# Moving the recurrent-branch evacuation of the input projection to the Scalar engine, with new gate banks and reordered vector work around it

A Trainium2 kernel in raw Bass, reviewed for correctness before it was run.

## The reference

~~~python
import math
import jax, jax.numpy as jnp
from jax import lax
import numpy as np
D_MODEL = 1024
BATCH = 1
SEQ = 256
DEPTH = 2
DEC_BATCH = 8
DEC_SEQ = 1
PAST_LEN = 2048
PAGE_SIZE = 128
POOL_WIDTH = D_MODEL // 2
LRU_WIDTH = D_MODEL - POOL_WIDTH
MIX_WIDTH = POOL_WIDTH + LRU_WIDTH
IN_WIDTH = POOL_WIDTH + 2 * LRU_WIDTH
POOL_WINDOWS = (2, 4, 8, 16)
N_POOL_GROUPS = len(POOL_WINDOWS)
POOL_GROUP_DIM = POOL_WIDTH // N_POOL_GROUPS
POOL_BUF = max(POOL_WINDOWS) - 1
N_LRU_HEADS = 8
LRU_HEAD_DIM = LRU_WIDTH // N_LRU_HEADS
CONV_WIDTH = 4
LRU_C = 8.0
D_FF = 128 * int(round(8 * D_MODEL / 3 / 128))
N_MOD = 9
ALPHA = (2 * DEPTH) ** 0.25
BETA = (8 * DEPTH) ** -0.25
LN_EPS = 1e-5
kernel_name = "hybrid_pool_rglru_macaron_deepnorm_step"
def layer_norm(x, g, b):
    xf = x.astype(jnp.float32)
    mu = jnp.mean(xf, -1, keepdims=True)
    var = jnp.mean(jnp.square(xf - mu), -1, keepdims=True)
    y = (xf - mu) * lax.rsqrt(var + LN_EPS)
    return (y * g.astype(jnp.float32) + b.astype(jnp.float32)).astype(x.dtype)
def modulate(x, shift, scale):
    return x * (1.0 + scale[:, None, :]) + shift[:, None, :]
def swiglu(h, w_gu, w_down):
    gu = jnp.einsum('bld,df->blf', h, w_gu)
    g, u = jnp.split(gu, 2, axis=-1)
    return jnp.einsum('blf,fd->bld', jax.nn.silu(g) * u, w_down)
def pool_mixer(u, buf, pos0, w_pool, pool_scale):
    B, L, _ = u.shape
    z = jnp.concatenate([buf.astype(u.dtype), u], axis=1)
    cs = jnp.cumsum(z.astype(jnp.float32), axis=1)
    cs = jnp.pad(cs, ((0, 0), (1, 0), (0, 0)))
    end = cs[:, POOL_BUF + 1:]
    pos = pos0 + jnp.arange(L)
    means = []
    for g, w in enumerate(POOL_WINDOWS):
        sl = slice(g * POOL_GROUP_DIM, (g + 1) * POOL_GROUP_DIM)
        start = cs[:, POOL_BUF + 1 - w: POOL_BUF + 1 - w + L, sl]
        cnt = jnp.minimum(pos + 1, w).astype(jnp.float32)[None, :, None]
        means.append((end[..., sl] - start) / cnt)
    pooled = jnp.concatenate(means, axis=-1).astype(u.dtype) - u
    pooled = pooled.reshape(B, L, N_POOL_GROUPS, POOL_GROUP_DIM)
    y = jnp.einsum('blgc,gcd->blgd', pooled, w_pool).reshape(B, L, POOL_WIDTH)
    return y * pool_scale, z[:, -POOL_BUF:]
def causal_conv(v, buf, conv_w, conv_b):
    L = v.shape[1]
    z = jnp.concatenate([buf.astype(v.dtype), v], axis=1)
    y = conv_b + sum(z[:, k:k + L] * conv_w[k] for k in range(CONV_WIDTH))
    return y, z[:, -(CONV_WIDTH - 1):]
def rglru(xc, h0, w_a, b_a, w_x, b_x, lam):
    B, L, _ = xc.shape
    xh = xc.reshape(B, L, N_LRU_HEADS, LRU_HEAD_DIM)
    r = jax.nn.sigmoid(jnp.einsum('blhi,hij->blhj', xh, w_a).reshape(B, L, LRU_WIDTH) + b_a)
    i = jax.nn.sigmoid(jnp.einsum('blhi,hij->blhj', xh, w_x).reshape(B, L, LRU_WIDTH) + b_x)
    log_a = -LRU_C * r.astype(jnp.float32) * jax.nn.softplus(-lam.astype(jnp.float32))
    a = jnp.exp(log_a)
    mult = jnp.sqrt(-jnp.expm1(2.0 * log_a))
    bx = mult * (i * xc).astype(jnp.float32)
    def step(h, inp):
        a_t, b_t = inp
        h = a_t * h + b_t
        return h, h
    hT, hs = lax.scan(step, h0.astype(jnp.float32), (jnp.swapaxes(a, 0, 1), jnp.swapaxes(bx, 0, 1)))
    return jnp.swapaxes(hs, 0, 1).astype(xc.dtype), hT.astype(h0.dtype)
def layer(x, c, st_pool, st_conv, st_h, pos0,
          w_ada, b_ada, ffn1_wgu, ffn1_wdown, w_in, w_out, w_pool, pool_scale,
          conv_w, conv_b, w_rg_a, b_rg_a, w_rg_x, b_rg_x, lru_lambda,
          ffn2_wgu, ffn2_wdown, ln_g, ln_b):
    B = x.shape[0]
    mod = (jax.nn.silu(c) @ w_ada + b_ada).reshape(B, N_MOD, D_MODEL)
    s1, sc1, g1, s2, sc2, g2, s3, sc3, g3 = [mod[:, k] for k in range(N_MOD)]
    h = modulate(x, s1, sc1)
    x = layer_norm(ALPHA * x + 0.5 * (1.0 + g1)[:, None] * swiglu(h, ffn1_wgu, ffn1_wdown), ln_g[0], ln_b[0])
    h = modulate(x, s2, sc2)
    proj = jnp.einsum('bld,de->ble', h, w_in)
    u_pool = proj[..., :POOL_WIDTH]
    u_lru = proj[..., POOL_WIDTH:POOL_WIDTH + LRU_WIDTH]
    u_gate = proj[..., POOL_WIDTH + LRU_WIDTH:]
    y_pool, new_pool = pool_mixer(u_pool, st_pool, pos0, w_pool, pool_scale)
    xc, new_conv = causal_conv(u_lru, st_conv, conv_w, conv_b)
    y_lru, new_h = rglru(xc, st_h, w_rg_a, b_rg_a, w_rg_x, b_rg_x, lru_lambda)
    y_lru = y_lru * jax.nn.gelu(u_gate)
    mix = jnp.einsum('ble,ed->bld', jnp.concatenate([y_pool, y_lru], axis=-1), w_out)
    x = layer_norm(ALPHA * x + (1.0 + g2)[:, None] * mix, ln_g[1], ln_b[1])
    h = modulate(x, s3, sc3)
    x = layer_norm(ALPHA * x + 0.5 * (1.0 + g3)[:, None] * swiglu(h, ffn2_wgu, ffn2_wdown), ln_g[2], ln_b[2])
    return x, new_pool, new_conv, new_h
def setup_inputs(seed: int = 0) -> dict:
    key = jax.random.key(seed)
    ks = jax.random.split(key, 32)
    f32 = jnp.float32
    n = lambda k, s, sc: jax.random.normal(k, s, f32) * sc
    u = jax.random.uniform(ks[20], (DEPTH, LRU_WIDTH), f32, 0.9, 0.999)
    s = u ** (1.0 / LRU_C)
    lam = jnp.log(s) - jnp.log1p(-s)
    return {
        "x_prompt": n(ks[0], (BATCH, SEQ, D_MODEL), 1.0),
        "x_sample": n(ks[1], (DEC_BATCH, DEC_SEQ, D_MODEL), 1.0),
        "state_pool": n(ks[2], (DEPTH, DEC_BATCH, POOL_BUF, POOL_WIDTH), 1.0),
        "state_conv": n(ks[3], (DEPTH, DEC_BATCH, CONV_WIDTH - 1, LRU_WIDTH), 1.0),
        "state_rglru": n(ks[4], (DEPTH, DEC_BATCH, LRU_WIDTH), 0.5),
        "c_prompt": n(ks[5], (BATCH, D_MODEL), 1.0),
        "c_sample": n(ks[6], (DEC_BATCH, D_MODEL), 1.0),
        "w_ada": n(ks[7], (DEPTH, D_MODEL, N_MOD * D_MODEL), 0.1 * D_MODEL ** -0.5),
        "b_ada": n(ks[8], (DEPTH, N_MOD * D_MODEL), 0.01),
        "ffn1_wgu": n(ks[9], (DEPTH, D_MODEL, 2 * D_FF), D_MODEL ** -0.5),
        "ffn1_wdown": n(ks[10], (DEPTH, D_FF, D_MODEL), BETA * D_FF ** -0.5),
        "w_in": n(ks[11], (DEPTH, D_MODEL, IN_WIDTH), D_MODEL ** -0.5),
        "w_out": n(ks[12], (DEPTH, MIX_WIDTH, D_MODEL), BETA * MIX_WIDTH ** -0.5),
        "w_pool": n(ks[13], (DEPTH, N_POOL_GROUPS, POOL_GROUP_DIM, POOL_GROUP_DIM), POOL_GROUP_DIM ** -0.5),
        "pool_scale": 1.0 + n(ks[14], (DEPTH, POOL_WIDTH), 0.1),
        "conv_w": n(ks[15], (DEPTH, CONV_WIDTH, LRU_WIDTH), CONV_WIDTH ** -0.5),
        "conv_b": n(ks[16], (DEPTH, LRU_WIDTH), 0.01),
        "w_rg_a": n(ks[17], (DEPTH, N_LRU_HEADS, LRU_HEAD_DIM, LRU_HEAD_DIM), LRU_HEAD_DIM ** -0.5),
        "b_rg_a": n(ks[18], (DEPTH, LRU_WIDTH), 0.01),
        "w_rg_x": n(ks[19], (DEPTH, N_LRU_HEADS, LRU_HEAD_DIM, LRU_HEAD_DIM), LRU_HEAD_DIM ** -0.5),
        "b_rg_x": n(ks[21], (DEPTH, LRU_WIDTH), 0.01),
        "lru_lambda": lam,
        "ffn2_wgu": n(ks[22], (DEPTH, D_MODEL, 2 * D_FF), D_MODEL ** -0.5),
        "ffn2_wdown": n(ks[23], (DEPTH, D_FF, D_MODEL), BETA * D_FF ** -0.5),
        "ln_g": 1.0 + n(ks[24], (DEPTH, 3, D_MODEL), 0.02),
        "ln_b": n(ks[25], (DEPTH, 3, D_MODEL), 0.02),
    }
def reference(x_prompt, x_sample, state_pool, state_conv, state_rglru, c_prompt, c_sample,
              w_ada, b_ada, ffn1_wgu, ffn1_wdown, w_in, w_out, w_pool, pool_scale,
              conv_w, conv_b, w_rg_a, b_rg_a, w_rg_x, b_rg_x, lru_lambda,
              ffn2_wgu, ffn2_wdown, ln_g, ln_b):
    bp = x_prompt.shape[0]
    dt = x_prompt.dtype
    zero_pool = jnp.zeros((bp, POOL_BUF, POOL_WIDTH), dt)
    zero_conv = jnp.zeros((bp, CONV_WIDTH - 1, LRU_WIDTH), dt)
    zero_h = jnp.zeros((bp, LRU_WIDTH), dt)
    xp, xs = x_prompt, x_sample
    pool_p, conv_p, h_p, pool_s, conv_s, h_s = [], [], [], [], [], []
    for l in range(DEPTH):
        wl = (w_ada[l], b_ada[l], ffn1_wgu[l], ffn1_wdown[l], w_in[l], w_out[l], w_pool[l], pool_scale[l],
              conv_w[l], conv_b[l], w_rg_a[l], b_rg_a[l], w_rg_x[l], b_rg_x[l], lru_lambda[l],
              ffn2_wgu[l], ffn2_wdown[l], ln_g[l], ln_b[l])
        xp, npool, nconv, nh = layer(xp, c_prompt, zero_pool, zero_conv, zero_h, 0, *wl)
        pool_p.append(npool); conv_p.append(nconv); h_p.append(nh)
        xs, npool, nconv, nh = layer(xs, c_sample, state_pool[l], state_conv[l], state_rglru[l], PAST_LEN, *wl)
        pool_s.append(npool); conv_s.append(nconv); h_s.append(nh)
    return (xp, xs,
            jnp.stack(pool_p), jnp.stack(conv_p), jnp.stack(h_p),
            jnp.stack(pool_s), jnp.stack(conv_s), jnp.stack(h_s))
_drawn_inputs = setup_inputs
def setup_inputs(seed=0):
    import zlib
    import numpy as np
    out = dict(_drawn_inputs(seed))
    spreads = {}
    factors = {'b_rg_a': 26.194, 'b_rg_x': 8.0}
    for name, (base, spread) in spreads.items():
        noise = np.random.default_rng([zlib.crc32(name.encode()), seed]).standard_normal(out[name].shape)
        drawn = base * np.exp(spread * noise) if base else spread * noise
        out[name] = __import__('jax').numpy.asarray(drawn.astype(out[name].dtype))
    for name, factor in factors.items():
        out[name] = (out[name] * factor).astype(out[name].dtype)
    return out
~~~

## The kernel before

This version passed the check below.

Parts that the change does not touch are left out, as marked.

~~~python
from contextlib import ExitStack
import concourse.bass as bass
from concourse import mybir
from concourse.alu_op_type import AluOpType as ALU
ACT = mybir.ActivationFunctionType
F32 = mybir.dt.float32
F32R = mybir.dt.float32r
AX_X = mybir.AxisListType.X
P = 128
SLOTS = 3
ADA_SLOTS = 4
WINDOWS = (2, 4, 8, 16)
VECTOR_STEPS = 176
class Own:
    def __init__(self, eng, sem):
        self.eng, self.sem, self.base, self.n = eng, sem, 0, 0
    def did(self, ins):
        ins.then_inc(self.sem, 1)
        self.n += 1
    def wait(self):
        self.eng.wait_ge(self.sem, self.base + self.n)
    def then(self, ins):
        self.did(ins)
        self.wait()
def trunk(nc: bass.Bass, x_prompt, x_sample, state_pool, state_conv, state_rglru, c_prompt, c_sample,
          w_ada, b_ada, ffn1_wgu, ffn1_wdown, w_in, w_out, w_pool, pool_scale, conv_w, conv_b,
          w_rg_a, b_rg_a, w_rg_x, b_rg_x, lru_lambda, ffn2_wgu, ffn2_wdown, ln_g, ln_b,
          y_prompt, y_sample, pool_prompt, conv_prompt, h_prompt, pool_sample, conv_sample, h_sample):
    DEPTH, D, _ = w_in.shape
    TP = x_prompt.shape[1]
    B = x_sample.shape[0]
    T = TP + B
    DT = D // P
    FT = ffn1_wdown.shape[1] // P
    WT = pool_scale.shape[1] // P
    BUF = state_pool.shape[2]
    CW = conv_w.shape[1]
    NMOD = w_ada.shape[2] // D
    HD = w_rg_a.shape[2]
    C = 1 + B
    ALPHA = (2 * DEPTH) ** 0.25
    EPS = 1e-5 / ALPHA ** 2
    LRU_C = 8.0
    assert (TP, DT, FT, WT, CW, HD, BUF) == (256, 8, 21, 4, 4, 64, 15)
    UP_UNITS, DOWN_UNITS, IN_UNITS, OUT_UNITS = FT, 12, 6, 6
    UNITS = 2 * (UP_UNITS + DOWN_UNITS) + IN_UNITS + OUT_UNITS
    UP = (0, UP_UNITS + DOWN_UNITS + IN_UNITS + OUT_UNITS)
    DOWN = (UP[0] + UP_UNITS, UP[1] + UP_UNITS)
    IN = DOWN[0] + DOWN_UNITS
    OUT = IN + IN_UNITS
    ROUNDS = UNITS // SLOTS
    assert UNITS % SLOTS == 0
    OUT_PLAN = [(0, 2, 0), (2, 3, 0), (5, 3, 0), (5, 3, 1), (2, 3, 1), (0, 2, 1)]
    S1, SC1, G1, S2, SC2, G2, S3, SC3, G3 = range(NMOD)
    CHUNKS = 4
    HALVES = 2
    PIECES = 4
    N_PARAM = 17
    with ExitStack() as ctx:
        def sb(name, shape, dt=F32, c=ctx):
            return c.enter_context(nc.sbuf_tensor(name, shape, dt))
        def sem(name):
            return ctx.enter_context(nc.semaphore(name))
# ... lines 64 to 74 left out
        with ExitStack() as c2:
            win_a = sb("win_a", [P, WT, BUF + T], c=c2)
            win_b = sb("win_b", [P, WT, BUF + T], c=c2)
            up = sb("up", [P, WT, BUF + T], c=c2)
            ul = sb("ul", [P, WT, CW - 1 + T], c=c2)
            xc = sb("xc", [P, WT, T], c=c2)
            rg = sb("rg", [P, WT, T], c=c2)
# ... lines 82 to 112 left out
        pT = sb("pT", [P, NMOD * DT + 6 * DT])
        qT = sb("qT", [P, 9 * WT])
        sp = sb("sp", [P, 10, WT])
        us = sb("us", [P, WT, B, BUF + 1])
        uls = sb("uls", [P, WT, B, CW])
        prod = sb("prod", [P, WT, B, CW])
        small = sb("small", [P, WT, B])
        h0 = sb("h0", [P, WT, B])
        wp = sb("wp", [P, WT, P])
        wg = sb("wg", [P, 2, WT, P])
        bank = [ctx.enter_context(nc.psum_tensor(f"bank{i}", [P, 512], F32)) for i in range(8)]
        ADA_PART = (6, 7)
        ADA_OUT = [(6, 6)] * NMOD
        ADA_OUT[S1], ADA_OUT[SC1] = (3, 3), (6, 5)
        MEAN, VAR = 4, 5
        GATE_BANKS = (4, 5, 0, 1, 4, 5, 0, 1)
        bias_mod = pT[:, 0:NMOD * DT].rearrange("p (v m) -> p v m", v=NMOD)
        ln_gT = pT[:, NMOD * DT:NMOD * DT + 3 * DT].rearrange("p (v m) -> p v m", v=3)
        ln_bT = pT[:, NMOD * DT + 3 * DT:NMOD * DT + 6 * DT].rearrange("p (v m) -> p v m", v=3)
        pscT, cbT, baT, bxT, lamT = (qT[:, WT * i:WT * (i + 1)] for i in (0, 5, 6, 7, 8))
        cwT = qT[:, WT:5 * WT].rearrange("p (k m) -> p k m", k=CW)
        c8, nc8 = sp[:, 0], sp[:, 1]
        x_landed = sem("x_landed")
        c_landed = sem("c_landed")
        param_landed = sem("param_landed")
        w_landed = [sem(f"w_landed{i}") for i in range(SLOTS)]
        ada_landed = [sem(f"ada_landed{i}") for i in range(ADA_SLOTS)]
        stored = sem("stored")
        y_stored = sem("y_stored")
        consts = sem("consts")
        lo_split = sem("lo_split")
        units_done = sem("units_done")
        gate_read = sem("gate_read")
        up_read = sem("up_read")
# ... lines 147 to 156 left out
        mod_out = sem("mod_out")
        half_out = sem("half_out")
        mod_read = sem("mod_read")
        prep_out = sem("prep_out")
        prep_read = sem("prep_read")
        sums_ready = sem("sums_ready")
        stat_out = sem("stat_out")
        centred = sem("centred")
        squared = sem("squared")
        std_ready = sem("std_ready")
        normed = sem("normed")
        x_scaled = sem("x_scaled")
        x_ready = sem("x_ready")
        coef_ready = sem("coef_ready")
        sample_full = sem("sample_full")
        in_read = sem("in_read")
        gates_read = sem("gates_read")
        gelu_done = sem("gelu_done")
        xc_ready = sem("xc_ready")
        gate_mm = sem("gate_mm")
        sig_done = sem("sig_done")
        pooled_ready = sem("pooled_ready")
        pool_mm = sem("pool_mm")
        ypool_done = sem("ypool_done")
        decay_done = sem("decay_done")
        ratio_ready = sem("ratio_ready")
        root_done = sem("root_done")
        ylru_done = sem("ylru_done")
        scan_done = sem("scan_done")
        out_read = sem("out_read")
        rows_out = sem("rows_out")
# ... lines 188 to 206 left out
        def _(sync):
            with sync.Fori(0, DEPTH) as l:
                def slot_free(unit):
                    sync.wait_ge(lo_split, l * UNITS + unit + 1)
                def load_unit(unit, slot, halves):
                    slot_free(unit)
                    for dst, src in halves:
                        sync.dma_start(dst, src).then_inc(w_landed[slot], 16)
                def tiles(slot, c):
                    return raw[:, slot].rearrange("p (k c) -> p k c", c=c)
# ... lines 217 to 219 left out
                def load_down(f, pair, third, unit):
                    dst, src = tiles(third, 2 * P), down_view[f][l, third, pair]
                    load_unit(unit, third, [(dst[:, 0:4], src[:, 0:4]), (dst[:, 4:7], src[:, 4:7])])
                def load_ada(v, chunks=range(CHUNKS)):
                    for c in chunks:
# ... lines 225 to 275 left out
        def _(pool):
# ... lines 277 to 293 left out
            with pool.Fori(0, DEPTH) as l:
                def load(dst, src):
                    pool.dma_start(dst, src).then_inc(param_landed, 16)
                lw = lambda a: a[l].rearrange("(r c) -> r c", c=P)
                nb, nl = NMOD * DT, 3 * DT
# ... lines 299 to 309 left out
                for k, a in enumerate((w_rg_a, w_rg_x)):
                    for e in range(2):
                        heads = a[l].rearrange("(m e) i j -> e i m j", e=2)[e]
                        load(wg[HD * e:HD * (e + 1), k, :, HD * e:HD * (e + 1)], heads)
                pool.dma_start(pool_sample[l, :, 0:BUF - 1], state_pool[l, :, 1:BUF]).then_inc(stored, 16)
                pool.dma_start(conv_sample[l, :, 0:CW - 2], state_conv[l, :, 1:CW - 1]).then_inc(stored, 16)
                for i, (g, b) in enumerate(((last_ln[:, 0], last_ln[:, 1]), (ln_gT[:, 0], ln_bT[:, 0]),
                                            (ln_gT[:, 1], ln_bT[:, 1]))):
# ... lines 318 to 327 left out
                for dst, a, b in ((pool_prompt[l, 0], 0, BUF), (pool_sample[l, :, BUF - 1], BUF, BUF + B),
                                  (conv_prompt[l, 0], 32, 32 + CW - 1),
                                  (conv_sample[l, :, CW - 2], 32 + CW - 1, 32 + CW - 1 + B),
                                  (h_prompt[l], 64, 65), (h_sample[l], 65, 65 + B)):
                    pool.dma_start(dst, s_rows[a:b, :]).then_inc(stored, 16)
                pool.wait_ge(stored, (l + 1) * (8 * 16))
        @block.tensor
        def _(pe):
# ... lines 336 to 352 left out
            def layer(l):
                def unit_ready(unit):
                    pe.wait_ge(lo_split, l * UNITS + unit + (1 + SLOTS))
                def product(out, hi, lo, r_hi, r_lo, start, stop, done=None):
                    pe.matmul(out, hi, r_hi, start=start, stop=False)
# ... lines 358 to 420 left out
                def down_pair(f, pair, gate):
                    for third in range(3):
# ... lines 423 to 427 left out
                        for i in range(2):
                            for k in range(7):
                                mm = product(bank[2 * (pair % 2) + i][:, 0:T], *weight(third, 2 * k + i),
                                             h_hi[:, 7 * third + k], h_lo[:, 7 * third + k],
                                             third == 0 and k == 0, third == 2 and k == 6)
                        mm.then_inc(units_done, 1)
                        if pair == 0 and third == 0:
                            ada_turn(gate, 0)
                            ada_turn(gate, 1)
                def feed_forward(f, vectors):
                    with pe.Fori(0, UP_UNITS // SLOTS) as r:
                        for j in range(SLOTS):
# ... lines 440 to 446 left out
                            if j == 0:
                                pe.wait_ge(up_read, turn)
                                for k in range(DT):
# ... lines 450 to 452 left out
                                    product(bank[2 * j + 1][:, 0:T], *weight(j, DT + k), m_hi[:, k], m_lo[:, k],
                                            k == 0, k == DT - 1, units_done)
                                continue
                            for k in range(DT):
# ... lines 457 to 459 left out
                            for k in range(DT):
                                product(bank[2 * j + 1][:, 0:T], *weight(j, DT + k), m_hi[:, k], m_lo[:, k],
                                        k == 0, k == DT - 1, units_done)
                    if f == 0:
                        ada_part(vectors[0], 0)
# ... lines 465 to 470 left out
                ada_part(SC1, 0)
                pe.wait_ge(param_landed, (l + 1) * (16 * N_PARAM))
                for m in range(WT):
                    transpose_rows(bank[0][:, m * 120:(m + 1) * 120], s_rows[0:B * BUF, m * P:(m + 1) * P])
                for m in range(WT):
                    transpose_rows(bank[1][:, m * 32:(m + 1) * 32], r_rows[:, m * P:(m + 1) * P])
                transpose_rows(bank[1][:, 128:248], p_rows[0:120, :])
                transpose_rows(bank[1][:, 248:284], q_rows[0:36, :]).then_inc(prep_out, 1)
                ada_turn(SC1, 0)
                ada_part(SC1, 1)
                ada_turn(SC1, 1)
                feed_forward(0, [G1, S2])
                norm_beside(0, SC2, G2)
                def recurrence_gates():
                    pe.wait_ge(xc_ready, l + 1)
                    pe.wait_ge(in_read, l * 4 + 4)
                    for i, b in enumerate(GATE_BANKS):
                        if i >= 4:
                            pe.wait_ge(sig_done, l * (2 * WT) + i - 3)
                        pe.matmul(bank[b][:, 0:T], wg[:, i // WT, i % WT, :], xc[:, i % WT, :],
                                  start=True, stop=True).then_inc(gate_mm, 1)
                for u in range(IN_UNITS):
                    if u == 1:
                        ada_turn(G2, 0)
                        ada_turn(G2, 1)
                    if u == 5:
                        recurrence_gates()
                        pe.wait_ge(sig_done, l * (2 * WT) + 6)
                    unit_ready(IN + u)
                    if u == 3:
                        pe.wait_ge(in_read, l * 4 + 1)
                    steps = [(i, k) for i in range(2) for k in range(DT)]
                    if u == 0:
                        steps.sort(key=lambda step: step[1])
                    for i, k in steps:
                        if u == 0 and i == 0:
                            inputs_ready(DT, k)
                        mm = product(bank[2 * (u % 3) + i][:, 0:T], *weight(u % SLOTS, 2 * k + i),
                                     m_hi[:, k], m_lo[:, k], k == 0, k == DT - 1)
                    mm.then_inc(units_done, 1)
                pe.wait_ge(pooled_ready, l + 1)
                pe.wait_ge(sig_done, (l + 1) * (2 * WT))
                for g in range(WT):
                    if g == 2:
                        pe.wait_ge(gates_read, l * 2 + 1)
                    pe.matmul(bank[g][:, 0:T], wp[:, g, :], z[:, g, :], start=True, stop=True)\
                      .then_inc(pool_mm, 1)
                ada_part(S3, 0)
                ada_part(S3, 1)
                pe.wait_ge(ypool_done, l * WT + WT)
                pe.wait_ge(gates_read, l * 2 + 2)
                for i, (m0, n, kh) in enumerate(OUT_PLAN):
                    unit_ready(OUT + i)
                    if i == 1:
                        ada_turn(S3, 0)
                        ada_turn(S3, 1)
                    if i == 2:
                        pe.wait_ge(mod_read, l * NMOD + (S3 + 2))
                    if i % 3 == 0:
                        inputs_ready(2 * DT, kh)
                    for m in range(n):
                        for k in range(4):
                            mm = product(bank[m0 + m][:, 0:T], *weight(i % SLOTS, k * n + m),
                                         m_hi[:, 4 * kh + k], m_lo[:, 4 * kh + k],
                                         kh == 0 and k == 0, kh == 1 and k == 3)
                    mm.then_inc(units_done, 1)
                pe.wait_ge(out_read, l * 3 + 1)
                norm_beside(1, SC3, G3)
# ... lines 539 to 552 left out
        def _(act):
# ... lines 554 to 559 left out
            def layer(l):
                def split(unit, rounds, slot):
                    act.wait_ge(w_landed[slot], (l * ROUNDS + rounds + 1) * 32)
                    act.wait_ge(units_done, l * UNITS + unit + 1)
                    act.activation(w_hi[:, slot], raw[:, slot], ACT.Copy).then_inc(hi_split, 1)
                def split_at(unit):
                    split(unit, unit // SLOTS, unit % SLOTS)
                def ada_copy(v, halves=(0, 1)):
                    for h in halves:
                        act.wait_ge(ada_used, l * (NMOD * CHUNKS) + (v * CHUNKS + 2 * h + 2 + ADA_SLOTS))
                        act.activation(part[:, h], bank[ADA_PART[h]][:, 0:P], ACT.Copy).then_inc(part_ready, 1)
                def norm(i, v):
                    act.activation(spare[:], eps[:], ACT.Sqrt)
# ... lines 573 to 581 left out
                def modulate(i, piece, m0=0, n=DT):
# ... lines 583 to 586 left out
                    def high(m):
                        act.wait_ge(m_full, l * (3 * DT) + (i * DT + m + 1))
                        act.activation(m_hi[:, m], sq[:, m], ACT.Copy).then_inc(m_hi_done, 1)
                    act.wait_ge(coef_ready, l * PIECES + (piece + 1))
                    full(m0)
# ... lines 592 to 598 left out
                def feed_forward(f, vectors):
                    with act.Fori(0, UP_UNITS // SLOTS) as r:
                        for j in range(SLOTS):
                            n = UP[f] + j + 2
                            split(r * SLOTS + n, r + n // SLOTS, n % SLOTS)
                            turn = l * (2 * FT) + r * SLOTS + (f * FT + j + 1)
                            act.wait_ge(gate_done, turn)
                            act.activation(gate_act[:], bank[2 * j][:, 0:T], ACT.Silu).then_inc(gate_read, 1)
                            act.wait_ge(up_read, turn + 3)
                            act.activation(h_hi[:, r * SLOTS + j], h_full[:], ACT.Copy).then_inc(h_hi_done, 1)
                    ada_copy(vectors[0])
                    for i in range(DOWN_UNITS - (2 if f else 0)):
                        split_at(DOWN[f] + i + 2)
                        if i == 1 and f == 0:
                            act.wait_ge(lam_ready, l + 1)
                            act.activation(sp[:, 4], sp[:, 3], ACT.Exp).then_inc(lam_exp, 1)
                        if i == 5 and len(vectors) > 1:
                            ada_copy(vectors[1])
                split_at(0)
                ada_copy(S1)
                ada_copy(SC1, (0,))
                modulate(0, 0, 0, 4)
                ada_copy(SC1, (1,))
                modulate(0, 1, 4, 4)
                split_at(1)
                feed_forward(0, [G1, S2])
                norm(0, SC2)
                modulate(1, 2)
                for i in range(IN_UNITS):
                    if i == 1:
                        ada_copy(G2)
                    if i < 5:
                        split_at(IN + i + 2)
                    if i >= 4:
                        act.wait_ge(x_ready, l * (3 * DT) + 2 * DT)
                        act.wait_ge(units_done, l * UNITS + IN + i + 1 + SLOTS)
                        for j in range(2):
                            o = act.activation(z[:, WT + 2 * (i - 4) + j], bank[2 * (i % 3) + j][:, 0:T],
                                               ACT.Copy)
                        o.then_inc(gates_read, 1)
                    if i == 4:
                        for n, gb in enumerate(GATE_BANKS):
                            act.wait_ge(gate_mm, l * (2 * WT) + n + 1)
                            dst, b = ((rg, baT), (ig, bxT))[n // WT]
                            m = n % WT
                            act.activation(dst[:, m], bank[gb][:, 0:T], ACT.Sigmoid,
                                           bias=b[:, m:m + 1]).then_inc(sig_done, 1)
                        act.wait_ge(sig_done, (l + 1) * (2 * WT))
                        for m in range(WT):
                            act.activation(tt[:, m], rg[:, m], ACT.Tanh, scale=c8[:, m:m + 1])\
                               .then_inc(decay_done, 1)
                        for m in range(WT):
                            act.activation(av[:, m], rg[:, m], ACT.Exp, scale=nc8[:, m:m + 1])\
                               .then_inc(decay_done, 1)
                for g in range(WT):
                    act.wait_ge(pool_mm, l * WT + g + 1)
                    act.activation(z[:, g], bank[g][:, 0:T], ACT.Copy, scale=pscT[:, g:g + 1])\
                       .then_inc(ypool_done, 1)
                act.wait_ge(ypool_done, (l + 1) * WT)
                act.activation(m_hi[:, 0:WT], z[:, 0:WT], ACT.Copy).then_inc(m_hi_done, 1)
                split_at(OUT + 1)
                ada_copy(S3, (0,))
                act.wait_ge(ratio_ready, l + 1)
                act.activation(rg[:], tt[:], ACT.Sqrt).then_inc(root_done, 1)
                ada_copy(S3, (1,))
                act.wait_ge(gates_read, l * 2 + 2)
                act.activation(z[:, WT:], z[:, WT:], ACT.Gelu_apprx_tanh).then_inc(gelu_done, 1)
                split_at(OUT + 2)
                act.wait_ge(ylru_done, l + 1)
                act.activation(m_hi[:, WT:], z[:, WT:], ACT.Copy).then_inc(m_hi_done, 1)
                for i in range(1, OUT_UNITS):
                    split_at(OUT + i + 2)
                norm(1, SC3)
                modulate(2, 3)
                feed_forward(1, [G3])
                norm(2, None)
            with act.Fori(0, DEPTH) as l:
                layer(l)
            for m in range(DT):
                act.wait_ge(normed, DEPTH * (3 * DT) + m + 1)
                act.activation(x[:, m], z[:, m], ACT.Identity, scale=ln_gT[:, 2, m:m + 1],
                               bias=ln_bT[:, 2, m:m + 1]).then_inc(final_x, 1)
        @block.vector
        def _(dve):
# ... lines 683 to 694 left out
            def layer(l):
                own.base, own.n = l * VECTOR_STEPS + prologue, 0
                def split(unit, slot):
                    dve.wait_ge(hi_split, l * UNITS + unit + 1)
                    dve.tensor_tensor(w_lo[:, slot], raw[:, slot], w_hi[:, slot].bitcast(F32), ALU.subtract)\
                       .then_inc(lo_split, 1)
# ... lines 701 to 716 left out
                def coefficients(shift, scale, g, b, m0=0, n=DT):
                    own.wait()
                    t = slice(m0, m0 + n)
                    g, b = (a[:, t].unsqueeze(2).broadcast_to([P, n, C]) for a in (g, b))
                    own.then(dve.tensor_tensor(coef[:, 1, t], mod[:, scale, t], b, ALU.mult))
                    own.did(dve.tensor_tensor(coef[:, 1, t], coef[:, 1, t], mod[:, shift, t], ALU.add))
                    dve.tensor_tensor(coef[:, 0, t], mod[:, scale, t], g, ALU.mult).then_inc(coef_ready, 1)
                def modulate_samples(piece, m0=0, n=DT):
                    t = slice(m0, m0 + n)
                    dve.wait_ge(coef_ready, l * PIECES + (piece + 1))
                    own.then(dve.tensor_tensor(sq[:, t, TP:T], z[:, t, TP:T], coef[:, 0, t, 1:C], ALU.mult))
                    dve.tensor_tensor(sq[:, t, TP:T], sq[:, t, TP:T], coef[:, 1, t, 1:C], ALU.add)\
                       .then_inc(sample_full, 1)
# ... lines 730 to 734 left out
                def residual(tiles, gate, read, first, last):
                    own.wait()
                    for m, b in tiles:
                        dve.wait_ge(x_ready, l * (3 * DT) + ({G1: 0, G2: DT, G3: 2 * DT}[gate] + m + 1))
# ... lines 739 to 755 left out
                def norm(i, shift=None, scale=None, units=()):
# ... lines 757 to 770 left out
                    own.did(dve.reciprocal(rstd[:], rstd[:]))
                    own.wait()
                    for m in range(DT):
                        o = dve.tensor_tensor(z[:, m, 0:TP], z[:, m, 0:TP], rstd[:, 0:TP], ALU.mult)
# ... lines 775 to 784 left out
                def negative_lambda():
                    own.did(dve.tensor_scalar(sp[:, 2], lamT, -1.0, None, ALU.mult))
                    own.wait()
                    dve.tensor_tensor(sp[:, 3], sp[:, 2], lamT, ALU.min).then_inc(lam_ready, 1)
                    dve.wait_ge(lam_ready, l + 1)
# ... lines 790 to 804 left out
                def feed_forward(f, gate, between):
                    with dve.Fori(0, UP_UNITS // SLOTS) as r:
                        for j in range(SLOTS):
                            n = UP[f] + j + 2
                            split(r * SLOTS + n, n % SLOTS)
                            turn = l * (2 * FT) + r * SLOTS + (f * FT + j + 1)
                            dve.wait_ge(units_done, l * UNITS + r * SLOTS + (UP[f] + j + 1 + SLOTS))
                            dve.wait_ge(gate_read, turn + 3)
                            dve.wait_ge(h_ready, turn)
# ... lines 814 to 819 left out
                    for i in range(DOWN_UNITS):
# ... lines 821 to 831 left out
                        if i % 3 == 2:
                            pair = i // 3
                            dve.wait_ge(units_done, l * UNITS + (DOWN[f] + i + 1 + SLOTS))
                            residual([(2 * pair + i, 2 * (pair % 2) + i) for i in range(2)], gate,
                                     (pair_read, l * 8 + (f * 4 + pair + 1 + 2)), 0, DT - 1)
                split(0, 0)
                dve.wait_ge(prep_out, l + 1)
                own.did(dve.tensor_copy(pT[:], bank[1][:, 128:248]))
                own.wait()
                scales = bias_mod[:, SC1::SC2 - SC1]
                own.did(dve.tensor_scalar(scales, scales, 1.0, None, ALU.add))
                own.did(dve.tensor_copy(qT[:], bank[1][:, 248:284]))
                turned = bank[1][:, 0:WT * 32].rearrange("p (m r) -> p m r", r=32)
                for m in range(WT):
                    own.did(dve.tensor_copy(uls[:, m, :, 0:CW - 1],
                                            turned[:, m, 0:B * (CW - 1)].rearrange("p (b t) -> p b t", b=B)))
                dve.tensor_copy(h0[:], turned[:, :, 24:24 + B]).then_inc(prep_read, 1)
                for m in range(WT):
                    o = dve.tensor_copy(us[:, m, :, 0:BUF],
                                        bank[0][:, m * B * BUF:(m + 1) * B * BUF].rearrange("p (b t) -> p b t", b=B))
                    if m < WT - 1:
                        own.did(o)
# ... lines 854 to 870 left out
                own.did(dve.tensor_copy(last_ln[:, 1], ln_bT[:, 2]))
                split(1, 1)
                feed_forward(0, G1, [G1, S2])
                norm(0, S2, SC2, [IN + 1])
                split_input(1)
                own.did(dve.memset(up[:, :, 0:BUF], 0.0))
                own.did(dve.memset(ul[:, :, 0:CW - 1], 0.0))
                def convolve(tiles):
                    for m in tiles:
                        own.did(dve.tensor_scalar(xc[:, m, 0:TP], ul[:, m, 0:TP], cwT[:, 0, m:m + 1],
                                                  cbT[:, m:m + 1], ALU.mult, ALU.add))
                    own.wait()
                    for k in range(1, CW):
                        for m in tiles:
                            own.did(dve.scalar_tensor_tensor(xc[:, m, 0:TP], ul[:, m, k:k + TP], cwT[:, k, m:m + 1],
                                                             xc[:, m, 0:TP], ALU.mult, ALU.add))
                        own.wait()
                def convolve_samples():
                    taps = cwT.rearrange("p k m -> p m k").unsqueeze(2).broadcast_to([P, WT, B, CW])
                    own.then(dve.tensor_tensor(prod[:], uls[:], taps, ALU.mult))
                    own.then(dve.tensor_reduce(small[:], prod[:], AX_X, ALU.add))
                    dve.tensor_tensor(xc[:, :, TP:T], small[:], cbT.unsqueeze(2).broadcast_to([P, WT, B]), ALU.add)\
                       .then_inc(xc_ready, 1)
                def window_sums():
                    own.wait()
                    dve.wait_ge(in_read, l * 4 + 2)
                    own.then(dve.tensor_tensor(win_a[:, :, 1:TP + BUF], up[:, :, 1:TP + BUF], up[:, :, 0:TP + BUF - 1],
                                               ALU.add))
                    for g, (dst, src) in ((1, (win_b, win_a)), (2, (win_a, win_b)), (3, (win_b, win_a))):
                        w = WINDOWS[g]
                        own.then(dve.tensor_tensor(dst[:, g:WT, w - 1:TP + BUF], src[:, g:WT, w - 1:TP + BUF],
                                                   src[:, g:WT, w // 2 - 1:TP + BUF - w // 2], ALU.add))
                def windows():
                    dve.wait_ge(x_ready, l * (3 * DT) + 2 * DT)
                    own.wait()
                    own.did(dve.tensor_copy(us[:, :, :, BUF], up[:, :, BUF + TP:]))
                    for g, w in enumerate(WINDOWS):
                        own.did(dve.scalar_tensor_tensor(z[:, g, 0:TP], (win_a, win_b)[g % 2][:, g, BUF:BUF + TP], 1.0 / w,
                                                         up[:, g, BUF:BUF + TP], ALU.mult, ALU.subtract))
                    own.wait()
                    for g, w in enumerate(WINDOWS):
                        own.did(dve.tensor_tensor(z[:, g, 0:16], (win_a, win_b)[g % 2][:, g, BUF:BUF + 16],
                                                  inv_head[:, g], ALU.mult))
                        own.did(dve.tensor_reduce(small[:, g], us[:, g, :, BUF + 1 - w:BUF + 1], AX_X, ALU.add))
                    own.wait()
                    own.did(dve.tensor_tensor(z[:, 0:WT, 0:16], z[:, 0:WT, 0:16], up[:, :, BUF:BUF + 16], ALU.subtract))
                    for g, w in enumerate(WINDOWS):
                        o = dve.scalar_tensor_tensor(z[:, g, TP:T], small[:, g], 1.0 / w, us[:, g, :, BUF],
                                                     ALU.mult, ALU.subtract)
                        if g < WT - 1:
                            own.did(o)
                    o.then_inc(pooled_ready, 1)
                for i in range(4):
                    split(IN + i + 2, (IN + i + 2) % SLOTS)
                    if i == 2:
                        window_sums()
                    if i == 3:
                        own.wait()
                        dve.wait_ge(in_read, l * 4 + 3)
                        convolve((0, 1))
                    dve.wait_ge(units_done, l * UNITS + (IN + i + 1 + SLOTS))
                    dst, pad = ((up, BUF), (ul, CW - 1))[i // 2]
                    m = 2 * (i % 2)
                    own.did(dve.tensor_copy(dst[:, m, pad:pad + T], bank[2 * (i % 3)][:, 0:T]))
                    dve.tensor_copy(dst[:, m + 1, pad:pad + T], bank[2 * (i % 3) + 1][:, 0:T])\
                       .then_inc(in_read, 1)
                own.wait()
                dve.wait_ge(in_read, l * 4 + 4)
                own.did(dve.tensor_copy(uls[:, :, :, CW - 1], ul[:, :, CW - 1 + TP:]))
                convolve((2, 3))
                convolve_samples()
                finish_vector(G2)
                split(OUT, OUT % SLOTS)
                windows()
                dve.wait_ge(sig_done, (l + 1) * (2 * WT))
                own.did(dve.tensor_tensor(ig[:], ig[:], xc[:], ALU.mult))
                dve.wait_ge(decay_done, (l + 1) * (2 * WT))
                own.then(dve.tensor_tensor(rg[:], av[:], av[:], ALU.mult))
                dve.scalar_tensor_tensor(tt[:], rg[:], 1.0, tt[:], ALU.add, ALU.mult).then_inc(ratio_ready, 1)
                own.did(dve.tensor_tensor(hs[:, :, TP:T], av[:, :, TP:T], h0[:], ALU.mult))
                dve.wait_ge(m_hi_done, l * (3 * DT + 2) + (2 * DT + 1))
                dve.tensor_tensor(m_lo[:, 0:WT], z[:, 0:WT], m_hi[:, 0:WT].bitcast(F32), ALU.subtract)\
                   .then_inc(m_ready, 1)
                split(OUT + 1, (OUT + 1) % SLOTS)
                dve.wait_ge(root_done, l + 1)
                own.then(dve.tensor_tensor(ig[:], ig[:], rg[:], ALU.mult))
                for m in range(WT):
                    own.did(dve.tensor_tensor_scan(hs[:, m, 0:TP], av[:, m, 0:TP], ig[:, m, 0:TP], 0.0,
                                                   ALU.mult, ALU.add))
                own.then(dve.tensor_tensor(hs[:, :, TP:T], hs[:, :, TP:T], ig[:, :, TP:T], ALU.add))
                own.wait()
                finish_vector(S3)
                dve.wait_ge(gelu_done, l + 1)
                dve.tensor_tensor(z[:, WT:], z[:, WT:], hs[:], ALU.mult).then_inc(ylru_done, 1)
                split(OUT + 2, (OUT + 2) % SLOTS)
                dve.wait_ge(m_hi_done, l * (3 * DT + 2) + (2 * DT + 2))
                dve.tensor_tensor(m_lo[:, WT:], z[:, WT:], m_hi[:, WT:].bitcast(F32), ALU.subtract)\
                   .then_inc(m_ready, 1)
                for i, (m0, n, kh) in enumerate(OUT_PLAN):
                    if 0 < i < OUT_UNITS - 2:
                        split(OUT + i + 2, (OUT + i + 2) % SLOTS)
                    if kh:
                        dve.wait_ge(units_done, l * UNITS + (OUT + i + 1 + SLOTS))
                        residual([(m, m) for m in range(m0, m0 + n)], G2, (out_read, l * 3 + (i - 2)), 5, 1)
                def turn_rows():
                    for i, (b, n) in enumerate(((2, BUF + B), (3, CW - 1 + B), (4, 1 + B))):
                        dve.wait_ge(rows_out, l * 3 + i + 1)
                        dve.tensor_copy(s_rows[32 * i:32 * i + n, :], bank[b][0:n, :]).then_inc(rows_ready, 1)
                norm(1, S3, SC3, [UP[1], UP[1] + 1])
                split_input(2)
                turn_rows()
                feed_forward(1, G3, [G3])
                norm(2)
                assert own.n == VECTOR_STEPS, own.n
            with dve.Fori(0, DEPTH) as l:
                layer(l)
# ... lines 987 to 991 left out
_INS = ['x_prompt', 'x_sample', 'state_pool', 'state_conv', 'state_rglru', 'c_prompt', 'c_sample', 'w_ada', 'b_ada',
        'ffn1_wgu', 'ffn1_wdown', 'w_in', 'w_out', 'w_pool', 'pool_scale', 'conv_w', 'conv_b', 'w_rg_a', 'b_rg_a',
        'w_rg_x', 'b_rg_x', 'lru_lambda', 'ffn2_wgu', 'ffn2_wdown', 'ln_g', 'ln_b']
def kernel(**inputs):
# ... lines 996 to 1006 left out
    for name in _INS:
        a = _np.ascontiguousarray(inputs[name])
        arrays[f"in_{name}_dram"] = a
        args.append(nc.dram_tensor(f"in_{name}_dram", a.shape, _mybir.dt.from_np(a.dtype), kind="ExternalInput").ap())
    for i, shape in enumerate(outs):
        args.append(nc.dram_tensor(f"out_{i}_dram", shape, _mybir.dt.float32, kind="ExternalOutput").ap())
# ... lines 1013 to 1016 left out
~~~

## The change

The Vector engine is the busy one during the input projection, so the two `u_lru` units are now copied out of PSUM by the Scalar engine. `in_read` is split into `up_copied` and `ul_copied` to match. The convolution moves ahead of the pooling window sums so that the recurrence gates can start sooner. The gate matmuls use six banks, so fewer of them wait for a sigmoid, and the third output-weight split moves ahead of the GELU step on both engines.

~~~diff
--- before.py
+++ after.py
@@ -9,9 +9,9 @@
 P = 128
 SLOTS = 3
 ADA_SLOTS = 4
 WINDOWS = (2, 4, 8, 16)
-VECTOR_STEPS = 176
+VECTOR_STEPS = 174
 class Own:
     def __init__(self, eng, sem):
         self.eng, self.sem, self.base, self.n = eng, sem, 0, 0
     def did(self, ins):
@@ -124,9 +124,9 @@
         ADA_PART = (6, 7)
         ADA_OUT = [(6, 6)] * NMOD
         ADA_OUT[S1], ADA_OUT[SC1] = (3, 3), (6, 5)
         MEAN, VAR = 4, 5
-        GATE_BANKS = (4, 5, 0, 1, 4, 5, 0, 1)
+        GATE_BANKS = (4, 5, 0, 1, 2, 3, 0, 1)
         bias_mod = pT[:, 0:NMOD * DT].rearrange("p (v m) -> p v m", v=NMOD)
         ln_gT = pT[:, NMOD * DT:NMOD * DT + 3 * DT].rearrange("p (v m) -> p v m", v=3)
         ln_bT = pT[:, NMOD * DT + 3 * DT:NMOD * DT + 6 * DT].rearrange("p (v m) -> p v m", v=3)
         pscT, cbT, baT, bxT, lamT = (qT[:, WT * i:WT * (i + 1)] for i in (0, 5, 6, 7, 8))
@@ -168,9 +168,10 @@
         x_scaled = sem("x_scaled")
         x_ready = sem("x_ready")
         coef_ready = sem("coef_ready")
         sample_full = sem("sample_full")
-        in_read = sem("in_read")
+        up_copied = sem("up_copied")
+        ul_copied = sem("ul_copied")
         gates_read = sem("gates_read")
         gelu_done = sem("gelu_done")
         xc_ready = sem("xc_ready")
         gate_mm = sem("gate_mm")
@@ -482,11 +483,11 @@
                 feed_forward(0, [G1, S2])
                 norm_beside(0, SC2, G2)
                 def recurrence_gates():
                     pe.wait_ge(xc_ready, l + 1)
-                    pe.wait_ge(in_read, l * 4 + 4)
+                    pe.wait_ge(gates_read, l * 2 + 1)
                     for i, b in enumerate(GATE_BANKS):
-                        if i >= 4:
+                        if i >= 6:
                             pe.wait_ge(sig_done, l * (2 * WT) + i - 3)
                         pe.matmul(bank[b][:, 0:T], wg[:, i // WT, i % WT, :], xc[:, i % WT, :],
                                   start=True, stop=True).then_inc(gate_mm, 1)
                 for u in range(IN_UNITS):
@@ -494,12 +495,12 @@
                         ada_turn(G2, 0)
                         ada_turn(G2, 1)
                     if u == 5:
                         recurrence_gates()
-                        pe.wait_ge(sig_done, l * (2 * WT) + 6)
+                        pe.wait_ge(sig_done, l * (2 * WT) + 2)
                     unit_ready(IN + u)
-                    if u == 3:
-                        pe.wait_ge(in_read, l * 4 + 1)
+                    if u in (3, 4):
+                        pe.wait_ge(up_copied, l * 2 + (u - 2))
                     steps = [(i, k) for i in range(2) for k in range(DT)]
                     if u == 0:
                         steps.sort(key=lambda step: step[1])
                     for i, k in steps:
@@ -510,10 +511,8 @@
                     mm.then_inc(units_done, 1)
                 pe.wait_ge(pooled_ready, l + 1)
                 pe.wait_ge(sig_done, (l + 1) * (2 * WT))
                 for g in range(WT):
-                    if g == 2:
-                        pe.wait_ge(gates_read, l * 2 + 1)
                     pe.matmul(bank[g][:, 0:T], wp[:, g, :], z[:, g, :], start=True, stop=True)\
                       .then_inc(pool_mm, 1)
                 ada_part(S3, 0)
                 ada_part(S3, 1)
@@ -628,8 +627,14 @@
                     if i == 1:
                         ada_copy(G2)
                     if i < 5:
                         split_at(IN + i + 2)
+                    if i in (2, 3):
+                        act.wait_ge(units_done, l * UNITS + IN + i + 1 + SLOTS)
+                        for j in range(2):
+                            o = act.activation(ul[:, 2 * (i - 2) + j, CW - 1:CW - 1 + T],
+                                               bank[2 * (i % 3) + j][:, 0:T], ACT.Copy)
+                        o.then_inc(ul_copied, 1)
                     if i >= 4:
                         act.wait_ge(x_ready, l * (3 * DT) + 2 * DT)
                         act.wait_ge(units_done, l * UNITS + IN + i + 1 + SLOTS)
                         for j in range(2):
@@ -660,11 +665,11 @@
                 ada_copy(S3, (0,))
                 act.wait_ge(ratio_ready, l + 1)
                 act.activation(rg[:], tt[:], ACT.Sqrt).then_inc(root_done, 1)
                 ada_copy(S3, (1,))
+                split_at(OUT + 2)
                 act.wait_ge(gates_read, l * 2 + 2)
                 act.activation(z[:, WT:], z[:, WT:], ACT.Gelu_apprx_tanh).then_inc(gelu_done, 1)
-                split_at(OUT + 2)
                 act.wait_ge(ylru_done, l + 1)
                 act.activation(m_hi[:, WT:], z[:, WT:], ACT.Copy).then_inc(m_hi_done, 1)
                 for i in range(1, OUT_UNITS):
                     split_at(OUT + i + 2)
@@ -892,9 +897,9 @@
                     dve.tensor_tensor(xc[:, :, TP:T], small[:], cbT.unsqueeze(2).broadcast_to([P, WT, B]), ALU.add)\
                        .then_inc(xc_ready, 1)
                 def window_sums():
                     own.wait()
-                    dve.wait_ge(in_read, l * 4 + 2)
+                    dve.wait_ge(up_copied, l * 2 + 2)
                     own.then(dve.tensor_tensor(win_a[:, :, 1:TP + BUF], up[:, :, 1:TP + BUF], up[:, :, 0:TP + BUF - 1],
                                                ALU.add))
                     for g, (dst, src) in ((1, (win_b, win_a)), (2, (win_a, win_b)), (3, (win_b, win_a))):
                         w = WINDOWS[g]
@@ -921,27 +926,22 @@
                             own.did(o)
                     o.then_inc(pooled_ready, 1)
                 for i in range(4):
                     split(IN + i + 2, (IN + i + 2) % SLOTS)
-                    if i == 2:
-                        window_sums()
-                    if i == 3:
-                        own.wait()
-                        dve.wait_ge(in_read, l * 4 + 3)
-                        convolve((0, 1))
-                    dve.wait_ge(units_done, l * UNITS + (IN + i + 1 + SLOTS))
-                    dst, pad = ((up, BUF), (ul, CW - 1))[i // 2]
-                    m = 2 * (i % 2)
-                    own.did(dve.tensor_copy(dst[:, m, pad:pad + T], bank[2 * (i % 3)][:, 0:T]))
-                    dve.tensor_copy(dst[:, m + 1, pad:pad + T], bank[2 * (i % 3) + 1][:, 0:T])\
-                       .then_inc(in_read, 1)
+                    if i < 2:
+                        dve.wait_ge(units_done, l * UNITS + (IN + i + 1 + SLOTS))
+                        own.did(dve.tensor_copy(up[:, 2 * i, BUF:BUF + T], bank[2 * i][:, 0:T]))
+                        dve.tensor_copy(up[:, 2 * i + 1, BUF:BUF + T], bank[2 * i + 1][:, 0:T]).then_inc(up_copied, 1)
                 own.wait()
-                dve.wait_ge(in_read, l * 4 + 4)
-                own.did(dve.tensor_copy(uls[:, :, :, CW - 1], ul[:, :, CW - 1 + TP:]))
+                dve.wait_ge(ul_copied, l * 2 + 1)
+                convolve((0, 1))
+                dve.wait_ge(ul_copied, l * 2 + 2)
+                own.then(dve.tensor_copy(uls[:, :, :, CW - 1], ul[:, :, CW - 1 + TP:]))
                 convolve((2, 3))
                 convolve_samples()
                 finish_vector(G2)
                 split(OUT, OUT % SLOTS)
+                window_sums()
                 windows()
                 dve.wait_ge(sig_done, (l + 1) * (2 * WT))
                 own.did(dve.tensor_tensor(ig[:], ig[:], xc[:], ALU.mult))
                 dve.wait_ge(decay_done, (l + 1) * (2 * WT))
@@ -959,11 +959,11 @@
                                                    ALU.mult, ALU.add))
                 own.then(dve.tensor_tensor(hs[:, :, TP:T], hs[:, :, TP:T], ig[:, :, TP:T], ALU.add))
                 own.wait()
                 finish_vector(S3)
+                split(OUT + 2, (OUT + 2) % SLOTS)
                 dve.wait_ge(gelu_done, l + 1)
                 dve.tensor_tensor(z[:, WT:], z[:, WT:], hs[:], ALU.mult).then_inc(ylru_done, 1)
-                split(OUT + 2, (OUT + 2) % SLOTS)
                 dve.wait_ge(m_hi_done, l * (3 * DT + 2) + (2 * DT + 2))
                 dve.tensor_tensor(m_lo[:, WT:], z[:, WT:], m_hi[:, WT:].bitcast(F32), ALU.subtract)\
                    .then_inc(m_ready, 1)
                 for i, (m0, n, kh) in enumerate(OUT_PLAN):
~~~

## The check

The check is the build for the chip, then a run in the instruction-level simulator with its race detector on. The run must end, and the outputs must be finite and agree with the reference within bounds. The ways it can end:

A. it passes
B. a data race: two accesses to the same memory (SBUF, PSUM or DRAM) that nothing orders, a PSUM bank conflict among them
C. a semaphore race: a wait that different increments can meet, or an increment or clear that is not ordered with a wait and can change what the wait sees
D. deadlock or hang: instructions wait on each other for ever, whether the build finds the cycle, the simulator stops, or the run times out
E. NaN or inf turns up in an output or on the way
F. wrong values: finite, but they differ from the reference by more than the check allows
G. a read of memory that was never written or still holds another tile's data, or an access out of bounds
H. the build refuses the kernel: no space, an operand or instruction that the hardware rules do not allow, or a check of the builder such as low-precision accumulation
I. the chip stops the program with an error

## The review, before the run

**PSUM banks (most risk).** Input unit u writes banks `2 * (u % 3) + i`, so units 0 to 5 use 0/1, 2/3, 4/5, 0/1, 2/3, 4/5.
- Units 0 and 1 are read by the Vector engine. Units 3 and 4 overwrite those banks after `pe.wait_ge(up_copied, l * 2 + (u - 2))`, which is +1 and +2. This matches two increments per layer.
- Units 2 (4/5) and 3 (0/1) are now read by the Scalar engine, using `bank[2 * (i % 3) + j]` with i = 2, 3. The indices match.
- Gates 0–3 overwrite 4, 5, 0, 1 after `xc_ready` and `gates_read` +1. `xc_ready` follows the Vector engine's wait for `ul_copied` +2. The Scalar engine raises `gates_read` after both `ul` copies in its own order.
- Gates 4 and 5 use banks 2/3, last held by unit 4, and `gates_read` +1 is exactly that evacuation.
- Gates 6 and 7 reuse 0/1 and wait for `sig_done` 3 and 4, which are the sigmoids of gates 2 and 3.
- Unit 5 rewrites 4/5 after `sig_done` +2, which covers gates 0 and 1.
- The pooling matmuls on banks 0–3 wait for all eight sigmoids. The dropped `g == 2` wait is covered, since the tensor engine already waited for `gates_read` +1.

**`ul`, now written by another engine.** The pads come from the Vector engine's memset and the interior from the Scalar engine, on disjoint bytes. The memset also precedes the split of IN+2, which unit 2 needs before the copy can begin.
- `convolve((0, 1))` waits for `ul_copied` +1 while the Scalar engine writes tiles 2 and 3. `uls` and `convolve((2, 3))` wait for +2.
- Only the second copy of each pair increments. The existing `gates_read` pair relies on the same in-order completion.
- `ul` comes from the scoped stack `c2`, so it probably shares space with feed-forward tensors. The Scalar engine writes after unit IN+2 completes, which follows every down-projection matmul on the tensor engine.

**Same-engine hazards on the Vector engine.** `window_sums` begins with `own.wait()` and `up_copied` +2, so both kinds of `up` copy are covered. `uls` uses `own.then`. `xc` is read again only after `sig_done`, which follows `xc_ready`. The Scalar engine may now write `rg`, `ig`, `tt` and `av` while the window sums run. `windows` already read `win_a` and `win_b` in that interval, so they should not share storage.

**Counts.** The loop loses two `own.did` calls (four become two). Changing `did` to `then` keeps the count, so 176 becomes 174 and the assert holds. `up_copied` and `ul_copied` rise by two per layer, matching `l * 2`.

**Deadlock.** The Scalar engine at i = 2 first splits IN+4 and then waits for unit IN+2, which needs only the Vector split made at i = 0. At i = 3 it splits IN+5, needing unit IN+2, and then waits for IN+3. That unit needs the split at i = 1 and `up_copied` +1.
- The Vector engine's splits of IN+4 and IN+5 need only those Scalar splits.
- At i = 4 the Scalar engine splits OUT, evacuates unit 4 and raises `gates_read` before any sigmoid wait. The gate matmuls can therefore start.
- The Vector engine's split of OUT uses the Scalar split made before the sigmoids.

**Moved output split.** The Scalar split of OUT+2 needs unit IN+5 done and the weights landed, neither of which depends on GELU. Both engines move it together and keep the split order OUT, OUT+1, OUT+2, OUT+3. `finish_vector(S3)` needs `ada_turn(S3)`, issued after `unit_ready(OUT + 1)`, so there is no cycle.

**Numerics.** A `Copy` from fp32 PSUM to fp32 SBUF keeps the values. The window and convolution arithmetic is unchanged.

**Least trust:** the cross-engine ownership of `ul` and its hidden storage neighbours. A leftover use of `in_read` in the omitted lines would stop the build, but every visible use has been replaced.

Chances: A 88%, B 5%, C 1%, D 2%, E 0.5%, F 1%, G 1%, H 1%, I 0.5%.

Forecast: A

## The result

The version passed the check.

## Why

The version passed. The visible code explains the pass in six places.

**Gate banks.** The gates now use banks 4, 5, 0, 1, 2, 3, 0, 1.
- Gates 0 to 3 overwrite units 2 and 3. The tensor engine waits for `xc_ready`, and the Vector engine raises that only after `dve.wait_ge(ul_copied, l * 2 + 2)`, so both pairs of Scalar copies out of those banks come first.
- Gates 4 and 5 overwrite unit 4 in banks 2 and 3. `xc_ready` says nothing about that unit. The new `pe.wait_ge(gates_read, l * 2 + 1)` does, because the Scalar engine's first `gates_read` increment of a layer follows its copies of unit 4. Without that line, unit 4's gate values could be lost or the bank could be read and written at once.
- Gates 6 and 7 reuse banks 0 and 1. `i - 3` gives `sig_done` 3 and 4, the sigmoids of gates 2 and 3.

**Unit 5 and the pooling products.** Unit 5 overwrites banks 4 and 5. The wait fell from 6 to 2, which fits because only gates 0 and 1 now use those banks. With the old tuple, a wait of 2 would have let unit 5 overwrite gates 4 and 5 before their sigmoids.

The removed `g == 2` wait is covered. The tensor engine has already waited for the same `gates_read` value, and all eight sigmoids are awaited before the pooling loop.

**`ul` has a new writer.** The Scalar engine writes tiles 0 and 1, then 2 and 3, with one increment per pair. That is two per layer, matching `l * 2`. `convolve((0, 1))` waits for the first increment, and the `uls` copy and `convolve((2, 3))` wait for the second. The pad memset touches other bytes. Had `convolve((2, 3))` been left behind the first increment only, it would have raced with the Scalar copy.

**`up` and the later window sums.** Units 3 and 4 wait for `up_copied` 1 and 2 before overwriting banks 0/1 and 2/3. `window_sums` waits for 2 and first does `own.wait()`. The sums now run while the Scalar engine may write `rg`, `ig`, `tt` and `av`. `windows` stood in that interval before too, reading `win_a` and `win_b`.

**Waits between engines.**
- The Scalar engine raises the first `gates_read` before its first wait for `gate_mm`, so the new wait closes no visible cycle.
- The split of `OUT + 2` now precedes the GELU step on both engines; the Scalar split itself waits for unit IN+5 and landed weights, and the Vector split waits for the Scalar split. Had the Scalar split landed behind `act.wait_ge(ylru_done, l + 1)`, the Vector engine would have waited for `hi_split` ahead of its product that raises `ylru_done`, and both would have stopped.

**Step count.** The loop's four `own.did` calls became two, and `uls` still counts one as `own.then`. So 176 becomes 174, and `assert own.n == VECTOR_STEPS, own.n` holds.

**Not settled.** Any tensors outside the scoped stack that share storage with `ul`, and the producer of `x_ready`, lie in lines left out, though all eight gates now depend on `x_ready` through `gates_read` (the last four already did through `sig_done`). No timing is shown, and every slip named here is not run.

## On a chip

No chip run is shown. Each Scalar pair of `ul` copies raises one increment, on its second copy, so the first copy's arrival rests on the engine finishing in order; the PSUM page of the Trainium skill calls that queue strict FIFO, but nothing shown measures this pair. The code's waits separate the bank accesses in the visible part, and whether moving the copies saves time is not run.

## The review in hindsight

The forecast was right. The deciding step was the bank map, unit by unit and gate by gate, above all "Gates 4 and 5 use banks 2/3, last held by unit 4, and `gates_read` +1 is exactly that evacuation." It also explains why the `g == 2` wait could go and why unit 5 needs only `sig_done` +2.

The window-sum argument was sound as well: it noticed that the Scalar engine's writes may now overlap the sums, and closed the point with the earlier placement of `windows`.

One gap remains. The section on `ul` treats a single layer and does not follow the second trip, where the Scalar engine overwrites what the Vector engine used to overwrite itself. The visible readers are ordered: the Vector engine's reads in layer l come before that layer's `xc_ready`, and the next layer's unit IN+2 comes after the gate matmuls in tensor-engine order. Any further reader of `ul` would be in lines left out. The review does mark `ul` as the place of least trust.

## What to carry to other kernels

When a PSUM evacuation moves to another engine, list for each bank the last reader before every overwrite, and check that a wait, direct or through a chain such as `xc_ready` here, covers that reader at the right count. When a bank tuple changes, recompute every wait that was derived from it, including those that get smaller or disappear. When work moves later in one engine's order, look at which other engines' reads and writes it can now overlap, and recount any asserted step total.
